# A change to a kernel

A Trainium2 kernel in Tile. Each change is traced through the code before it is run; then its result is given, and at the end why.

## The inputs

From the reference program:

~~~python
D_MODEL = 1024
BATCH = 1
SEQ = 1024
DEPTH = 1
DEC_BATCH = 1
DEC_SEQ = 32
PAST_LEN = 512
CHUNK = 64
CONV_W = 4
D_LRU = D_MODEL
LRU_HEADS = 8
LRU_BLOCK = D_LRU // LRU_HEADS
LRU_C = 8.0
D_SSD = D_MODEL
SSD_HEADS = 16
SSD_HEAD_DIM = D_SSD // SSD_HEADS
SSD_GROUPS = 2
SSD_HPG = SSD_HEADS // SSD_GROUPS
SSD_STATE = 128
D_XBC = D_SSD + 2 * SSD_GROUPS * SSD_STATE
D_MIX = D_LRU + D_SSD
IN_COLS = 2 * D_LRU + D_XBC + D_SSD + SSD_HEADS
EPS = 1e-6
kernel_name = "hawk_ssd_parallel_streaming_encoder_step"
_drawn_inputs = setup_inputs
def setup_inputs(seed: int = 0) -> dict:
    key = jax.random.key(seed)
    ks = jax.random.split(key, 32)
    nrm = lambda k, s, sc: jax.random.normal(k, s, jnp.float32) * sc
    a0 = jax.random.uniform(ks[20], (DEPTH, D_LRU), jnp.float32, 0.9, 0.999)
    dt0 = jnp.exp(jax.random.uniform(ks[21], (DEPTH, SSD_HEADS), jnp.float32,
                                     np.log(1e-3), np.log(1e-1)))
    return {
        'x_prompt': nrm(ks[0], (BATCH, SEQ, D_MODEL), 1.0),
        'x_sample': nrm(ks[1], (DEC_BATCH, DEC_SEQ, D_MODEL), 1.0),
        'c_prompt': nrm(ks[2], (BATCH, D_MODEL), 1.0),
        'c_sample': nrm(ks[3], (DEC_BATCH, D_MODEL), 1.0),
        'state_lru_conv': nrm(ks[4], (DEPTH, DEC_BATCH, CONV_W - 1, D_LRU), 1.0),
        'state_lru_h': nrm(ks[5], (DEPTH, DEC_BATCH, D_LRU), 1.0),
        'state_ssd_conv': nrm(ks[6], (DEPTH, DEC_BATCH, CONV_W - 1, D_XBC), 1.0),
        'state_ssd': nrm(ks[7], (DEPTH, DEC_BATCH, SSD_GROUPS, SSD_HPG, SSD_HEAD_DIM, SSD_STATE), 0.1),
        'norm_g': 1.0 + nrm(ks[8], (DEPTH, D_MODEL), 0.02),
        'w_ada': nrm(ks[9], (DEPTH, D_MODEL, 3 * D_MODEL), 0.5 * D_MODEL ** -0.5),
        'b_ada': nrm(ks[10], (DEPTH, 3 * D_MODEL), 0.01),
        'w_in': nrm(ks[11], (DEPTH, D_MODEL, IN_COLS), D_MODEL ** -0.5),
        'lru_conv_w': nrm(ks[12], (DEPTH, CONV_W, D_LRU), CONV_W ** -0.5),
        'lru_conv_b': nrm(ks[13], (DEPTH, D_LRU), 0.01),
        'lru_w_a': nrm(ks[14], (DEPTH, LRU_HEADS, LRU_BLOCK, LRU_BLOCK), LRU_BLOCK ** -0.5),
        'lru_b_a': nrm(ks[15], (DEPTH, D_LRU), 0.01),
        'lru_w_x': nrm(ks[16], (DEPTH, LRU_HEADS, LRU_BLOCK, LRU_BLOCK), LRU_BLOCK ** -0.5),
        'lru_b_x': nrm(ks[17], (DEPTH, D_LRU), 0.01),
        'lru_lambda': jnp.log(a0) - jnp.log1p(-a0),
        'ssd_conv_w': nrm(ks[18], (DEPTH, CONV_W, D_XBC), CONV_W ** -0.5),
        'ssd_conv_b': nrm(ks[19], (DEPTH, D_XBC), 0.01),
        'ssd_dt_bias': dt0 + jnp.log(-jnp.expm1(-dt0)),
        'ssd_a_log': jnp.log(jax.random.uniform(ks[22], (DEPTH, SSD_HEADS), jnp.float32, 1.0, 16.0)),
        'ssd_d': 1.0 + nrm(ks[23], (DEPTH, SSD_HEADS), 0.1),
        'ssd_norm_g': 1.0 + nrm(ks[24], (DEPTH, D_SSD), 0.02),
        'w_out': nrm(ks[25], (DEPTH, D_MIX, D_MODEL), D_MIX ** -0.5),
        'final_norm_g': 1.0 + nrm(ks[26], (D_MODEL,), 0.02),
    }
def setup_inputs(seed=0):
    import zlib
    import numpy as np
    out = dict(_drawn_inputs(seed))
    spreads = {}
    factors = {'lru_b_a': 26.518,
     'lru_b_x': 8.0,
     'ssd_conv_b': 3.297,
     'ssd_d': 8.0,
     'ssd_norm_g': 27.243,
     'final_norm_g': 7.664}
    for name, (base, spread) in spreads.items():
        noise = np.random.default_rng([zlib.crc32(name.encode()), seed]).standard_normal(out[name].shape)
        drawn = base * np.exp(spread * noise) if base else spread * noise
        out[name] = __import__('jax').numpy.asarray(drawn.astype(out[name].dtype))
    for name, factor in factors.items():
        out[name] = (out[name] * factor).astype(out[name].dtype)
    return out
~~~

## The kernel

This version passes the check below. Parts that the changes do not touch are left out, as marked.

~~~python
from contextlib import ExitStack
import concourse.bass as bass
import concourse.tile as tile
from concourse import mybir
from concourse._compat import with_exitstack
from concourse.masks import make_identity
F32 = mybir.dt.float32
F32R = mybir.dt.float32r
AF = mybir.ActivationFunctionType
OP = mybir.AluOpType
D = 1024
T = 1024
TS = 32
KT = 8
Q = 128
NCH = 8
TW = 1060
S0 = 1028
HW = 1058
RAW = TW + 3
EPS = 1e-6
BLK = ((0, 384), (384, 384), (768, 290))
OBLK = ((0, 384), (384, 384), (768, 292))
OW = 384
P_NG, P_BADA, P_LCW, P_LCB = 0, 8, 32, 64
P_BA, P_BX, P_LAM = 72, 80, 88
P_SCW, P_SCB, P_SD, P_SNG, P_FG = 96, 144, 156, 164, 172
P_LH, P_LCS, P_SCS = 180, 188, 212
P_DTB, P_ALOG = 248, 264
NPAR = 280
WARM = 8
@with_exitstack
def encoder_step(ctx: ExitStack, tc: tile.TileContext, a, o):
    nc = tc.nc
    PS = bass.MemoryType.PSUM
    left = tc.using_default_side("left")
    ctx.enter_context(left)
    const = ctx.enter_context(tc.tile_pool(name="const", bufs=1))
    wpool = ctx.enter_context(tc.tile_pool(name="wpool", bufs=2))
    psum = ctx.enter_context(tc.tile_pool(name="psum", bufs=4, space=PS))
    dram = ctx.enter_context(tc.tile_pool(name="dram", bufs=1, space=bass.MemoryType.DRAM))
    dma = nc.sync.dma_start
    def pbank(shape, name, tag="g"):
        return psum.tile(shape, F32, name=name, tag=tag)
    cT = const.tile([128, KT, 2], F32, name="cT")
    par = const.tile([128, NPAR], F32, name="par")
    def pc(base, i=0, n=1):
        return par[:, base + i:base + i + n]
    ident = const.tile([128, 128], F32, name="ident")
    ones = const.tile([128, 160], F32, name="ones")
    eps = const.tile([128, 1], F32, name="eps")
    ge = const.tile([128, 128], F32, name="ge")
    sel = const.tile([4, 2], F32, name="sel")
    def fetch_unit(src):
        raw = wpool.tile([128, KT, 128], F32, name="wraw", tag="wraw", bufs=3)
        dma(raw, src)
        return raw
    def split_unit(raw, pool=None, tag="", eng=nc.vector):
        hi = (pool or wpool).tile([128, KT, 128], F32R, name="whi", tag="whi" + tag, bufs=1 if pool else 3)
        nc.scalar.copy(hi, raw)
        lo = (pool or wpool).tile([128, KT, 128], F32R, name="wlo", tag="wlo" + tag, bufs=1 if pool else 3)
        eng.tensor_sub(lo, raw, hi.bitcast(F32))
        return hi, lo
    def load_unit(src):
        return split_unit(fetch_unit(src))
    sc = const.tile([128, KT, 2], F32, name="sc")
    cst = const.tile([128, KT, 4], F32R, name="cst")
    Acol = const.tile([128, KT, 2], F32, name="Acol")
    gate = const.tile([128, KT, 2], F32, name="gate")
    b1 = const.tile([128, KT], F32, name="b1")
    def ada_split(ps, w):
        for kk in range(KT):
            nc.tensor.matmul(ps, lhsT=cst[:, kk, :], rhs=w[0][:, kk, :], start=(kk == 0), stop=False)
            nc.tensor.matmul(ps, lhsT=cst[:, kk, :], rhs=w[1][:, kk, :], start=False, stop=(kk == KT - 1))
    def ada_columns(row, r, k0, n):
        pcol = pbank([128, n, 2], "ada_c")
        for i in range(n):
            nc.tensor.matmul(pcol[:, i, :], lhsT=row[0:r, (k0 + i) * 128:(k0 + i + 1) * 128], rhs=sel[0:r],
                             start=True, stop=True)
        return pcol
    with tc.using_default_side("right"):
        rpool = ctx.enter_context(tc.tile_pool(name="rpool", bufs=1))
    hpool_cm = tc.tile_pool(name="hpool", bufs=1)
    hpool = hpool_cm.__enter__()
    hhi = hpool.tile([128, KT, HW], F32R, name="hhi")
    hlo = hpool.tile([128, KT, HW], F32R, name="hlo")
    cpool_cm = tc.tile_pool(name="cpool", bufs=1)
    cpool = cpool_cm.__enter__()
    st_cm = tc.tile_pool(name="startup", bufs=1)
# ... lines 90 to 92 left out
    xrs = st.tile([128, 9], F32, name="xrs")
    def load_x(i):
        if i < 7:
            xtok[i] = st.tile([128, D], F32, name=f"xtok{i}")
        else:
            xtok[i] = cpool.tile([128, D], F32, name=f"xtok{i}", tag="u", bufs=2)
        dma(xtok[i][0:xtiles[i][1]], xtiles[i][0])
    def stat_x(i):
        r = xtiles[i][1]
        rs = xrs[0:r, i:i + 1]
        junk = cpool.tile([128, D], F32, name="junk", tag="zs", bufs=1)
        nc.scalar.activation(junk[0:r], xtok[i][0:r], AF.Square, accum_out=rs)
        nc.scalar.activation(rs, rs, AF.Sqrt, scale=1.0 / D, bias=eps[0:r])
    def norm_x(i):
        r = xtiles[i][1]
        rs = xrs[0:r, i:i + 1]
        nc.vector.reciprocal(rs, rs)
        nc.vector.tensor_scalar(xtok[i][0:r], xtok[i][0:r], rs, None, op0=OP.mult)
    def h_tile(g, k):
        c0 = BLK[g][0]
# ... lines 113 to 118 left out
        parts = [(0, off, 0)] if g < 2 else [(0, 256, 0), (256, 288, 1)]
        for (s, e, w) in parts:
            sl = slice(c0 + s, c0 + e)
            nc.scalar.activation(hhi[:, k, sl], ps[:, s:e], AF.Copy, scale=Acol[:, k, w:w + 1])
            nc.vector.scalar_tensor_tensor(hlo[:, k, sl], ps[:, s:e], Acol[:, k, w:w + 1],
                                           hhi[:, k, sl].bitcast(F32), op0=OP.mult, op1=OP.subtract)
    def mm_part(out, w, b, kk):
        hi, lo = w
        c0, n = BLK[b]
        hh = hhi[:, kk, c0:c0 + n]
        hl = hlo[:, kk, c0:c0 + n]
        nc.tensor.matmul(out, lhsT=hi[:, kk, :], rhs=hh, start=(kk == 0), stop=False)
        nc.tensor.matmul(out, lhsT=hi[:, kk, :], rhs=hl, start=False, stop=False)
        nc.tensor.matmul(out, lhsT=lo[:, kk, :], rhs=hh, start=False, stop=(kk == KT - 1))
    def mm_block(out, w, b):
        for kk in range(KT):
            mm_part(out, w, b, kk)
    EV = {0: ((0, 384, 0, 0),), 1: ((0, 384, 384, 0),), 2: ((0, 256, 768, 0), (256, 288, S0, 1))}
    def evacuate(dst, off, func, banks, P, order):
        sb = wpool.tile([128, 2], F32, name="sb", tag="sb", bufs=3)
        nc.vector.tensor_copy(sb[0:P], banks[2][0:P, 288:290])
        for b in order:
            for (s, e, d, w) in EV[b]:
                nc.scalar.activation(dst[0:P, off + d:off + d + e - s], banks[b][0:P, s:e], func,
                                     bias=sb[0:P, w:w + 1])
    def project(w, order=(2, 0, 1), banks=None):
        banks = dict(banks or {})
        for b in order:
            if b not in banks:
                banks[b] = pbank([128, BLK[b][1]], f"pj{b}", tag="main")
                mm_block(banks[b], w, b)
        return banks
    wdt = st.tile([128, KT, 16], F32, name="wdt")
    wd = st.tile([128, KT, 48], F32R, name="wd")
    dtp = st.tile([48, TW], F32, name="dtp")
    dsb = st.tile([48, 2], F32, name="dsb")
    srow = st.tile([4, D], F32, name="srow", tag="srow", bufs=1)
    shift = st.tile([128, KT, 2], F32, name="shift")
    bk_b0, bk_b1 = {}, {}
    def dt_part(pd, b, kk):
        c0, n = BLK[b]
        nc.tensor.matmul(pd, lhsT=wd[:, kk, :], rhs=hhi[:, kk, c0:c0 + n], start=(kk == 0), stop=False)
        nc.tensor.matmul(pd, lhsT=wd[:, kk, :], rhs=hlo[:, kk, c0:c0 + n], start=False, stop=(kk == KT - 1))
    def dt_out(pd, b):
        for (s, e, d, w) in EV[b]:
            nc.scalar.copy(dtp[:, d:d + e - s], pd[:, s:e])
    with tc.manual_schedule():
# ... lines 166 to 179 left out
        nc.vector.tensor_scalar(b1, pc(P_BADA, 8, 8), 1.0, None, op0=OP.add)
        def scale_columns(k):
            pcol = ada_columns(srow, 2, k, 4)
            ac = Acol[:, k:k + 4, :]
            nc.vector.tensor_add(ac, pcol, b1[:, k:k + 4, None].to_broadcast([128, 4, 2]))
            nc.vector.tensor_mul(ac, ac, pc(P_NG, k, 4)[:, :, None].to_broadcast([128, 4, 2]))
        for u in range(KT):
            raw = st.tile([128, KT, 128], F32, name="sraw", tag="sraw", bufs=4)
# ... lines 188 to 209 left out
        def sh_fetch():
            if len(shr) < len(seq):
                shr.append(fetch_unit(seq[len(shr)]))
        def sh_split(u):
            q = u if u < 5 else u + 1
            shw[u] = split_unit(shr[q], eng=nc.gpsimd if u % 3 == 0 else nc.vector)
            sh_fetch()
        def sh_mm(u):
            shp[u] = pbank([4, 128], "ada_s")
            ada_split(shp[u], shw.pop(u))
        def sh_row(u):
            nc.vector.tensor_copy(hrow[:, u * 128:(u + 1) * 128], shp.pop(u))
# ... lines 222 to 242 left out
        hrow = st.tile([4, D], F32, name="hrow", tag="srow", bufs=1)
# ... lines 244 to 296 left out
        for kk in range(KT):
# ... lines 298 to 304 left out
    dtv = const.tile([128, 9, 16], F32, name="dtv")
    nc.gpsimd.memset(dtv, -1.0e4)
    pt = pbank([128, 9, 48], "dtT")
    for c in range(9):
        t0, L = (c * 128, 128) if c < 8 else (S0, TS)
        nc.tensor.transpose(pt[0:L, c, :], dtp[:, t0:t0 + L], ident[0:48, 0:48])
    for (L, c0, n) in ((128, 0, 8), (32, 8, 1)):
# ... lines 312 to 314 left out
    dt_tm = const.tile([128, 9, 16], F32, name="dt_tm")
    w_tm = const.tile([128, 9, 16], F32, name="w_tm")
    dec_bc = const.tile([128, 10, 16], F32, name="dec_bc")
    sp8 = const.tile([128, 8], F32, name="sp8")
    sp8n = const.tile([128, 8], F32, name="sp8n")
    sp16n = const.tile([128, 8], F32, name="sp16n")
    dA_d = dram.tile([16, TW], F32, name="dA_d")
    E_d = dram.tile([16, TW], F32, name="E_d")
    cso = const.tile([128, 20, 2, 3], F32, name="cso")
    def to_raw(banks, unit, state, order=(2, 0, 1)):
        raw = cpool.tile([128, RAW], F32, name="raw", tag="raw", bufs=2)
        nc.gpsimd.memset(raw[:, 0:3], 0.0)
        nc.gpsimd.memset(raw[:, 1027:1028], 0.0)
        nc.gpsimd.tensor_copy(raw[:, 1028:1031], state)
        evacuate(raw, 3, AF.Identity, banks, 128, order)
        nc.gpsimd.tensor_copy(cso[:, unit, 0, :], raw[:, 1024:1027])
        nc.gpsimd.tensor_copy(cso[:, unit, 1, :], raw[:, 1060:1063])
        return raw
    def ssd_raw(banks, t, order=(2, 0, 1)):
        return to_raw(banks, 8 + t, par[:, P_SCS + 3 * t:P_SCS + 3 * t + 3], order)
    def lru_raw(banks, t):
        return to_raw(banks, t, par[:, P_LCS + 3 * t:P_LCS + 3 * t + 3])
    def conv(raw, wcol, bcol):
        u = cpool.tile([128, TW], F32, name="u", tag="u", bufs=2)
        nc.scalar.activation(u, raw[:, 3:3 + TW], AF.Identity, scale=wcol(3), bias=bcol)
        for k in range(3):
            nc.vector.scalar_tensor_tensor(u, raw[:, k:k + TW], wcol(k), u, op0=OP.mult, op1=OP.add)
        return u
    def ssd_conv(raw, t):
        return conv(raw, lambda k: pc(P_SCW, 12 * k + t), pc(P_SCB, t))
    ss_cm = tc.tile_pool(name="ssdc", bufs=1)
    st_cm.__exit__(None, None, None)
    scn = ss_cm.__enter__()
    CT = scn.tile([128, 2, TW], F32, name="CT")
    CBm = scn.tile([128, 2, TW], F32, name="CBm")
    B_tm = scn.tile([128, 2, 9, 128], F32, name="B_tm")
    mask = scn.tile([128, TW], F32, name="mask")
    nc.gpsimd.memset(mask, 1.0)
    nc.gpsimd.affine_select(out=mask[:, 0:T], in_=mask[:, 0:T], pattern=[[0, 8], [1, 128]],
                            compare_op=OP.is_gt, fill=0.0, base=0, channel_multiplier=-1)
    nc.gpsimd.affine_select(out=mask[:, S0:TW], in_=mask[:, S0:TW], pattern=[[1, 32]],
                            compare_op=OP.is_gt, fill=0.0, base=0, channel_multiplier=-1)
    nc.gpsimd.memset(CBm[:, :, T:TW], 0.0)
    yz_d = dram.tile([8, 128, TW], F32, name="yz_d")
    tw_cm = tc.tile_pool(name="ssdw", bufs=1)
    tw = tw_cm.__enter__()
    def softplus(buf, out, v, w):
        t1, t2, t3 = (buf[:, i * w:(i + 1) * w] for i in range(3))
        nc.scalar.activation(t1, v, AF.Abs)
        nc.scalar.activation(t1, t1, AF.Exp, scale=-1.0)
        nc.vector.tensor_scalar(t2, t1, 2.0, None, op0=OP.add)
        nc.vector.reciprocal(t2, t2)
        nc.vector.tensor_mul(t1, t1, t2)
        nc.vector.tensor_mul(t2, t1, t1)
        nc.vector.tensor_scalar(t3, t2, 1.0 / 17, 1.0 / 15, op0=OP.mult, op1=OP.add)
        for d in (13, 11, 9, 7, 5, 3, 1):
            nc.vector.tensor_mul(t3, t3, t2)
            nc.vector.tensor_scalar(t3, t3, 1.0 / d, None, op0=OP.add)
        nc.vector.scalar_tensor_tensor(t3, t1, 2.0, t3, op0=OP.mult, op1=OP.mult)
        nc.vector.scalar_tensor_tensor(out, v, 0.0, t3, op0=OP.max, op1=OP.add)
    def dt_chain():
        buf = tw.tile([128, TW], F32, name="dtbuf", tag="y", bufs=1)
        flat = [t.rearrange("p c h -> p (c h)") for t in (dt_tm, w_tm, dtv)]
        softplus(buf, flat[0], flat[2], 144)
        nega = buf[:, 0:16]
        nc.scalar.activation(nega, pc(P_ALOG, 0, 16), AF.Exp)
        nc.vector.tensor_scalar(nega, nega, -1.0, None, op0=OP.mult)
        dA = buf[:, 144:288]
        nc.vector.tensor_mul(dA.rearrange("p (c h) -> p c h", h=16), dt_tm, nega[:, None, :].to_broadcast([128, 9, 16]))
        ps = pbank([128, 2, 144], "cs")
        nc.tensor.matmul(ps[:, 0, :], lhsT=ge, rhs=dA, start=True, stop=True)
        nc.tensor.matmul(ps[:, 1, :], lhsT=ones[:, 0:128], rhs=dA, start=True, stop=True)
        Ee = buf[:, 288:432]
        cs = buf[:, 432:576]
# ... lines 389 to 392 left out
        nc.vector.tensor_mul(flat[1], cs, flat[0])
        nc.gpsimd.memset(dec_bc, 0.0)
        nc.scalar.activation(dec_bc[:, 1:8, :].rearrange("p c h -> p (c h)"), ps[:, 1, 16:128], AF.Exp)
        nc.scalar.activation(dec_bc[:, 9, :], ps[:, 1, 128:144], AF.Exp)
        rows = tw.tile([128, TW], F32, name="dtrows", tag="E", bufs=1)
        nc.gpsimd.memset(rows[:, 0:328], 0.0)
        for i, (t, dst) in enumerate(((dA, dA_d), (Ee, E_d))):
            o0 = 164 * i
            pt = pbank([128, 160], "dtT2")
            nc.tensor.transpose(pt[:, 0:128], t[:, 0:128], ident)
            nc.tensor.transpose(pt[0:16, 128:160], t[0:32, 128:144], ident[0:32, 0:32])
            nc.vector.tensor_copy(rows[:, o0:o0 + 128], pt[:, 0:128])
            nc.vector.tensor_copy(rows[0:16, o0 + 132:o0 + 164], pt[0:16, 128:160])
            for c in range(NCH):
                dma(dst[:, c * 128:(c + 1) * 128], rows[c * 16:(c + 1) * 16, o0:o0 + 128])
            dma(dst[:, T:TW], rows[0:16, o0 + 128:o0 + 164])
        lamn = tw.tile([128, 32], F32, name="lamn", tag="lamn", bufs=1)
        nc.vector.tensor_scalar(lamn[:, 0:8], pc(P_LAM, 0, 8), -1.0, None, op0=OP.mult)
        softplus(lamn[:, 8:32], sp8, lamn[:, 0:8], 8)
        nc.vector.tensor_scalar(sp8, sp8, 8.0, None, op0=OP.mult)
        nc.vector.tensor_scalar(sp8n, sp8, -1.0, None, op0=OP.mult)
        nc.vector.tensor_scalar(sp16n, sp8, -2.0, None, op0=OP.mult)
    def chunk_cols(c):
        return (c * Q, Q) if c < NCH else (S0, TS)
    BT = {}
    def b_post(g, banks, order):
        u = ssd_conv(ssd_raw(banks, 8 + g, order), 8 + g)
        bt = tw.tile([128, TW], F32, name="bt", tag="M", bufs=2)
        nc.scalar.activation(bt, u, AF.Silu)
        BT[g] = bt
        for cs_ in (range(0, 4), range(4, 8), range(8, 9)):
            n = len(cs_)
            pt = pbank([128, n, 128], "bT")
            for i, c in enumerate(cs_):
                c0, L = chunk_cols(c)
                nc.tensor.transpose(pt[0:L, i, :], bt[:, c0:c0 + L], ident)
            nc.scalar.copy(B_tm[0:L, g, cs_[0]:cs_[0] + n, :], pt[0:L])
    def c_post(g, banks):
        u = ssd_conv(ssd_raw(banks, 10 + g), 10 + g)
        nc.scalar.activation(CT[:, g, :], u, AF.Silu)
        for cs_ in (range(0, 4), range(4, 8), range(8, 9)):
            n = len(cs_)
            L = chunk_cols(cs_[0])[1]
            pt = pbank([128, n, L], "cb")
            for i, c in enumerate(cs_):
                c0, L = chunk_cols(c)
                nc.tensor.matmul(pt[0:L, i, :], lhsT=BT[g][:, c0:c0 + L], rhs=CT[:, g, c0:c0 + L],
                                 start=True, stop=True)
            c0 = chunk_cols(cs_[0])[0]
            dst = CBm[0:L, g, c0:c0 + n * L].rearrange("p (c l) -> p c l", l=L)
            nc.vector.tensor_mul(dst, pt[0:L], ge[0:L, None, 0:L].to_broadcast([L, n, L]))
    b_post(0, bk_b0, (0, 1, 2))
    b_post(1, project(wB1, (2, 0, 1), bk_b1), (0, 2, 1))
    dt_chain()
    for g in range(2):
        w = load_unit(a["w_in"][26 + g])
        c_post(g, project(w))
    ssqs = {}
    batches = (range(0, 4), range(4, 8), range(8, 9))
    def ssd_chain(j, bx):
        g = j // 4
        E = tw.tile([128, TW], F32, name="E", tag="E", bufs=1)
        for h in range(2):
            dma(E[64 * h:64 * h + 64, :], E_d[2 * j + h:2 * j + h + 1, :].to_broadcast([64, TW]))
        st0 = tw.tile([128, 128], F32, name="st0", tag="st0", bufs=2)
        dma(st0, a["s_ssd"][j])
        Ms = []
        for h in range(2):
            M = tw.tile([128, TW], F32, name="M", tag="M", bufs=2)
            dma(M, dA_d[2 * j + h:2 * j + h + 1, :].to_broadcast([128, TW]))
            nc.vector.tensor_tensor_scan(M, M, mask, 0.0, op0=OP.add, op1=OP.mult)
            nc.scalar.activation(M, M, AF.Exp)
            nc.vector.tensor_mul(M, M, CBm[:, g, :])
            Ms.append(M)
        xs = ssd_conv(bx, j)
        nc.scalar.activation(xs, xs, AF.Silu)
        xdt = tw.tile([128, 9, 2, 64], F32, name="xdt", tag="xdt", bufs=1)
        xw = tw.tile([128, 9, 2, 64], F32, name="xw", tag="xw", bufs=1)
        dS = tw.tile([128, 128, 10], F32, name="dS", tag="dS", bufs=1)
        dk = tw.tile([128, 128, 10], F32, name="dk", tag="dk", bufs=1)
        nc.gpsimd.tensor_copy(dS[:, :, 8], st0)
        nc.scalar.copy(dk.rearrange("p (h q) c -> p h q c", h=2),
                       dec_bc[:, :, 2 * j:2 * j + 2].rearrange("p c h -> p h c")[:, :, None, :]
                       .to_broadcast([128, 2, 64, 10]))
        for cs_ in batches:
            n = len(cs_)
            c0 = cs_[0]
            pt = pbank([128, n, 2, 64], "xsT")
            for i, c in enumerate(cs_):
                t0, L = chunk_cols(c)
                nc.tensor.transpose(pt[0:L, i].rearrange("p h q -> p (h q)"), xs[:, t0:t0 + L], ident)
            for (dst, tab) in ((xdt, dt_tm), (xw, w_tm)):
                nc.vector.tensor_mul(dst[0:L, c0:c0 + n], pt[0:L],
                                     tab[0:L, c0:c0 + n, 2 * j:2 * j + 2, None].to_broadcast([L, n, 2, 64]))
            pd = pbank([128, n, 128], "dS")
            for i, c in enumerate(cs_):
                nc.tensor.matmul(pd[:, i, :], lhsT=B_tm[0:L, g, c, :],
                                 rhs=xw[0:L, c].rearrange("p h q -> p (h q)"), start=True, stop=True)
            e0 = c0 if c0 < 8 else 9
            nc.scalar.copy(dS[:, :, e0:e0 + n].rearrange("p q c -> p c q"), pd)
        stt = dS
        nc.vector.tensor_tensor_scan(stt.rearrange("p q c -> p (q c)"), dk.rearrange("p q c -> p (q c)"),
                                     dS.rearrange("p q c -> p (q c)"), 0.0, op0=OP.mult, op1=OP.add)
        sfin = tw.tile([128, 2, 128], F32, name="sfin", tag="sfin", bufs=2)
        nc.gpsimd.tensor_copy(sfin[:, 0, :], stt[:, :, 7])
        nc.gpsimd.tensor_copy(sfin[:, 1, :], stt[:, :, 9])
        dma(o["new_ssd"][j], sfin)
        return xs, xdt, stt, Ms, E
    def ssd_out(j, xs, xdt, stt, Ms, E):
        g = j // 4
        y = tw.tile([128, TW], F32, name="y", tag="y", bufs=1)
        nc.gpsimd.memset(y[:, T:S0], 0.0)
        for cs_ in batches:
            t0, L = chunk_cols(cs_[0])
            n = len(cs_)
            yd = pbank([128, n, L], "yd")
            for i, c in enumerate(cs_):
                c0, L = chunk_cols(c)
                for h in range(2):
                    nc.tensor.matmul(yd[64 * h:64 * h + 64, i, :], lhsT=xdt[0:L, c, h, :],
                                     rhs=Ms[h][0:L, c0:c0 + L], start=True, stop=True)
            sl = slice(t0, t0 + n * L)
            nc.vector.scalar_tensor_tensor(y[:, sl], xs[:, sl], pc(P_SD, j), yd.rearrange("p c l -> p (c l)"),
                                           op0=OP.mult, op1=OP.add)
            prev = [c for c in cs_ if c > 0]
            yo = pbank([128, len(prev), L], "yo")
            for i, c in enumerate(prev):
                c0, L = chunk_cols(c)
                e = c - 1 if c < 8 else 8
                nc.tensor.matmul(yo[:, i, :], lhsT=stt[:, :, e], rhs=CT[:, g, c0:c0 + L], start=True, stop=True)
            sl = slice(chunk_cols(prev[0])[0], t0 + n * L)
            yf = yo.rearrange("p c l -> p (c l)")
            nc.vector.tensor_mul(yf, yf, E[:, sl])
            nc.vector.tensor_add(y[:, sl], y[:, sl], yf)
        return y
    def ssd_z(bz):
        zs = cpool.tile([128, TW], F32, name="zs", tag="zs", bufs=1)
        nc.gpsimd.memset(zs[:, T:S0], 0.0)
        evacuate(zs, 0, AF.Silu, bz, 128, (2, 0, 1))
        return zs
    def ssd_gate(j, y, zs):
        g = j // 4
        nc.vector.tensor_mul(y, y, zs)
        dma(yz_d[j], y)
        if j % 4 == 0:
            ssqs[g] = rpool.tile([128, TW], F32, name="ssq", tag="ssq", bufs=1)
            nc.scalar.activation(ssqs[g], y, AF.Square)
        else:
            nc.scalar.activation(zs, y, AF.Square)
            nc.vector.tensor_add(ssqs[g], ssqs[g], zs)
    rstd_d = dram.tile([2, TW], F32, name="rstd_d")
    def group_rstd(g):
        r1 = cpool.tile([1, TW], F32, name="r1", tag="zs", bufs=1)
        for (c0, n) in OBLK:
            ps = pbank([1, n], "gs")
            nc.tensor.matmul(ps, lhsT=ones[:, 0:1], rhs=ssqs[g][:, c0:c0 + n], start=True, stop=True)
            nc.scalar.activation(r1[:, c0:c0 + n], ps, AF.Sqrt, scale=1.0 / 512, bias=eps[0:1])
        s1 = dram.tile([1, TW], F32, name=f"std_d{g}")
        dma(s1, r1)
        q = cpool.tile([106, 10], F32, name="q10", tag="q10", bufs=1)
        dma(q, s1.rearrange("u (p f) -> (u p) f", f=10))
        nc.vector.reciprocal(q, q)
        dma(rstd_d[g:g + 1, :].rearrange("u (p f) -> (u p) f", f=10), q)
    gate_rows = {}
    def gate_row(k):
        ps = pbank([4, 128], "ada_s")
        ada_split(ps, load_unit(a["w_ada"][16 + k]))
        gate_rows[k] = wpool.tile([4, 128], F32, name="ada_row", tag="ada_row", bufs=2)
        nc.vector.tensor_copy(gate_rows[k], ps)
    def gate_column(k):
        pcol = ada_columns(gate_rows.pop(k), 4, 0, 1)
        nc.vector.tensor_scalar(gate[:, k, :], pcol[:, 0, :], pc(P_BADA, 16 + k), None, op0=OP.add)
    bx = ssd_raw(project(load_unit(a["w_in"][16])), 0)
    for j in range(8):
        parts = ssd_chain(j, bx)
        if j == 5:
            group_rstd(0)
        if j:
            ssd_gate(j - 1, y, zs)
        y = ssd_out(j, *parts)
        if j:
            gate_column(j - 1)
        bx = project(load_unit(a["w_in"][17 + j if j < 7 else 0]))
        bx = ssd_raw(bx, j + 1) if j < 7 else lru_raw(bx, 0)
        zs = ssd_z(project(load_unit(a["w_in"][28 + j])))
        gate_row(j)
    ssd_gate(7, y, zs)
    tw_cm.__exit__(None, None, None)
    ss_cm.__exit__(None, None, None)
    with tc.using_default_side("right"):
        ypool = ctx.enter_context(tc.tile_pool(name="ypool", bufs=1))
        y_lru = ypool.tile([128, KT, TW], F32, name="y_lru")
    nh = const.tile([128, 2, 8], F32, name="nh")
    lr_cm = tc.tile_pool(name="lru", bufs=1)
    lr = lr_cm.__enter__()
    LB = ((0, 354), (354, 354), (708, 352))
    def lru_chain(j, bx):
        wg = lr.tile([128, 256], F32, name="wg", tag="wg", bufs=1)
        dma(wg, a["w_gates"][j])
        gh = lr.tile([128, 256], F32R, name="gh", tag="gh", bufs=1)
        nc.scalar.copy(gh, wg)
        gl = lr.tile([128, 256], F32R, name="gl", tag="gl", bufs=1)
        nc.vector.tensor_sub(gl, wg, gh.bitcast(F32))
        u = conv(bx, lambda k: pc(P_LCW, 8 * k + j), pc(P_LCB, j))
        uh = lr.tile([128, TW], F32R, name="uh", tag="uh")
        nc.scalar.copy(uh, u)
        ul = lr.tile([128, TW], F32R, name="ul", tag="ul")
        nc.vector.tensor_sub(ul, u, uh.bitcast(F32))
        r = lr.tile([128, TW], F32, name="r", tag="r")
        ig = lr.tile([128, TW], F32, name="ig", tag="ig")
        for (w0, dst, bcol) in ((0, r, pc(P_BA, j)), (128, ig, pc(P_BX, j))):
            for (c0, n) in LB:
                ps = pbank([128, n], "gt")
                nc.tensor.matmul(ps, lhsT=gh[:, w0:w0 + 128], rhs=uh[:, c0:c0 + n], start=True, stop=False)
                nc.tensor.matmul(ps, lhsT=gh[:, w0:w0 + 128], rhs=ul[:, c0:c0 + n], start=False, stop=False)
                nc.tensor.matmul(ps, lhsT=gl[:, w0:w0 + 128], rhs=uh[:, c0:c0 + n], start=False, stop=True)
                nc.scalar.activation(dst[:, c0:c0 + n], ps, AF.Sigmoid, bias=bcol)
        at = lr.tile([128, TW], F32, name="at", tag="at")
        nc.scalar.activation(at, r, AF.Exp, scale=sp8n[:, j:j + 1])
        a2 = lr.tile([128, TW], F32, name="a2", tag="a2")
        nc.scalar.activation(a2, r, AF.Exp, scale=sp16n[:, j:j + 1])
        nc.scalar.activation(r, r, AF.Tanh, scale=sp8[:, j:j + 1])
        nc.vector.scalar_tensor_tensor(r, a2, 1.0, r, op0=OP.add, op1=OP.mult)
        nc.scalar.activation(r, r, AF.Sqrt)
        nc.vector.memset(r[:, 0:1], 1.0)
        nc.vector.tensor_mul(ig, ig, u)
        nc.vector.tensor_mul(ig, ig, r)
        h = lr.tile([128, TW], F32, name="h", tag="h")
        nc.vector.tensor_tensor_scan(h[:, 0:S0], at[:, 0:S0], ig[:, 0:S0], 0.0, op0=OP.mult, op1=OP.add)
        nc.vector.tensor_tensor_scan(h[:, S0:TW], at[:, S0:TW], ig[:, S0:TW], pc(P_LH, j),
                                     op0=OP.mult, op1=OP.add)
        nc.gpsimd.tensor_copy(nh[:, 0, j:j + 1], h[:, 1023:1024])
        nc.gpsimd.tensor_copy(nh[:, 1, j:j + 1], h[:, 1059:1060])
        return h
    for j in range(8):
        h = lru_chain(j, bx)
        if j == 1:
            group_rstd(1)
            gate_column(7)
        if j < 7:
            bx = lru_raw(project(load_unit(a["w_in"][j + 1])), j + 1)
        bg = project(load_unit(a["w_in"][8 + j]))
        yj = y_lru[:, j, :]
        nc.gpsimd.memset(yj[:, T:S0], 0.0)
        evacuate(yj, 0, AF.Silu, bg, 128, (2, 0, 1))
        nc.vector.tensor_mul(yj, yj, h)
    dma(o["new_conv"], cso)
    dma(o["new_h"], nh)
    lr_cm.__exit__(None, None, None)
    cpool_cm.__exit__(None, None, None)
    hpool_cm.__exit__(None, None, None)
    opa = ctx.enter_context(tc.tile_pool(name="opa", bufs=1))
    op = ctx.enter_context(tc.tile_pool(name="outp", bufs=1))
    for bi, (c0, n) in enumerate(OBLK):
        yh, yl = ((opa if bi % 2 == 0 else op).tile([128, 16, OW], F32R, name=f"y{i}", tag=f"y{i}") for i in "hl")
        rb = (ypool if bi == 0 else op).tile([128, 2, OW], F32, name="rb", tag="rb", bufs=1)
        for g in range(2):
            dma(rb[:, g, 0:n], rstd_d[g:g + 1, c0:c0 + n].to_broadcast([128, n]))
        for k in list(range(8, 16)) + list(range(8)):
            if k >= 8:
                src = ypool.tile([128, OW], F32, name="yz", tag="yz", bufs=2)[:, 0:n]
                dma(src, yz_d[k - 8, :, c0:c0 + n])
                nc.vector.scalar_tensor_tensor(src, src, pc(P_SNG, k - 8), rb[:, (k - 8) // 4, 0:n],
                                               op0=OP.mult, op1=OP.mult)
            else:
                src = y_lru[:, k, c0:c0 + n]
            nc.scalar.copy(yh[:, k, 0:n], src)
            eng = nc.gpsimd if bi == 0 and k < 7 else nc.vector
            eng.tensor_sub(yl[:, k, 0:n], src, yh[:, k, 0:n].bitcast(F32))
        ot = op.tile([128, KT, OW], F32, name="ot", tag="ot", bufs=1)
        scr = rpool.tile([128, TW], F32, name="scr", tag="ssq", bufs=1)
        acc = scr[:, 0:OW]
        rs = scr[:, OW:2 * OW]
        def out_mm(ps, w, half, ks):
            for kk in ks:
                k = half * 8 + kk
                first = half == 1 and kk == 0
                last = half == 0 and kk == KT - 1
                nc.tensor.matmul(ps, lhsT=w[0][:, kk, :], rhs=yh[:, k, 0:n], start=first, stop=False)
                nc.tensor.matmul(ps, lhsT=w[0][:, kk, :], rhs=yl[:, k, 0:n], start=False, stop=False)
                nc.tensor.matmul(ps, lhsT=w[1][:, kk, :], rhs=yh[:, k, 0:n], start=False, stop=last)
        def out_post(d, ps):
            xr = op.tile([128, OW], F32, name="xr", tag="xr", bufs=2)
            dma(xr[:, 0:n], a["xT"][d * 128:(d + 1) * 128, c0:c0 + n])
            m = min(n, S0 - c0)
            nc.vector.scalar_tensor_tensor(ot[:, d, 0:m], ps[:, 0:m], gate[:, d, 0:1], xr[:, 0:m],
# ... lines 679 to 684 left out
            else:
                sq = op.tile([128, OW], F32, name="osq", tag="osq", bufs=1)
                nc.scalar.activation(sq[:, 0:n], ot[:, d, 0:n], AF.Square)
                nc.vector.tensor_add(acc[:, 0:n], acc[:, 0:n], sq[:, 0:n])
        d0 = 0
        if bi == 0:
            pss = [pbank([128, n], "mix", tag="main") for d in range(2)]
            for d in range(2):
                out_mm(pss[d], load_unit(a["w_out"][d, 1]), 1, range(KT))
            ws = []
            for d in range(2):
                ws.append(load_unit(a["w_out"][d, 0]))
                out_mm(pss[d], ws[d], 0, range(KT - 1))
            for d in range(2):
                out_mm(pss[d], ws[d], 0, (KT - 1,))
                out_post(d, pss[d])
            d0 = 2
        for d in range(d0, KT):
            ps = pbank([128, n], "mix", tag="main")
            for half in (1, 0):
                out_mm(ps, load_unit(a["w_out"][d, half]), half, range(KT))
            out_post(d, ps)
        ps = pbank([128, n], "fs")
        nc.tensor.matmul(ps, lhsT=ones[:, 0:128], rhs=acc[:, 0:n], start=True, stop=True)
        nc.scalar.activation(rs[:, 0:n], ps, AF.Sqrt, scale=1.0 / D, bias=eps)
        nc.vector.reciprocal(rs[:, 0:n], rs[:, 0:n])
        for d in range(KT):
            nc.vector.scalar_tensor_tensor(ot[:, d, 0:n], ot[:, d, 0:n], pc(P_FG, d), rs[:, 0:n],
                                           op0=OP.mult, op1=OP.mult)
            dma(o["yT"][d * 128:(d + 1) * 128, c0:c0 + n], ot[:, d, 0:n])
_TC = {"schedule_with_timeline_sim": True}
def _lay_out(i):
    import numpy as np
    f = {k: np.asarray(v) for k, v in i.items()}
    a = {}
    def cols(v):
        return v.reshape(-1, 128).T
    def units(w):
        k, n = w.shape
        return w.reshape(k // 1024, 8, 128, n // 128, 128).transpose(3, 0, 2, 1, 4)
    a["cT"] = np.stack([f["c_prompt"][0].reshape(8, 128).T, f["c_sample"][0].reshape(8, 128).T], axis=-1)
    a["par"] = np.concatenate(
        [cols(f["norm_g"][0]), cols(f["b_ada"][0])]
        + [cols(f["lru_conv_w"][0, k]) for k in range(4)]
        + [cols(f[n][0]) for n in ("lru_conv_b", "lru_b_a", "lru_b_x", "lru_lambda")]
        + [cols(f["ssd_conv_w"][0, k]) for k in range(4)]
        + [cols(f["ssd_conv_b"][0]), cols(np.repeat(f["ssd_d"][0], 64)), cols(f["ssd_norm_g"][0]),
           cols(f["final_norm_g"]), cols(f["state_lru_h"][0, 0])]
        + [f["state_lru_conv"][0, 0].reshape(3, 8, 128).transpose(2, 1, 0).reshape(128, 24),
           f["state_ssd_conv"][0, 0].reshape(3, 12, 128).transpose(2, 1, 0).reshape(128, 36),
           np.tile(f["ssd_dt_bias"], (128, 1)), np.tile(f["ssd_a_log"], (128, 1))], axis=1)
    a["x_prompt"] = f["x_prompt"][0]
    a["x_sample"] = f["x_sample"][0]
    xT = np.zeros((1024, TW), f["x_prompt"].dtype)
    xT[:, 0:T] = f["x_prompt"][0].T
    xT[:, S0:TW] = f["x_sample"][0].T
    a["xT"] = xT
    a["w_ada"] = units(f["w_ada"][0])[:, 0]
    a["w_in"] = units(f["w_in"][0][:, 0:4608])[:, 0]
    a["w_dt"] = f["w_in"][0][:, 4608:4624].reshape(8, 128, 16).transpose(1, 0, 2)
    a["w_out"] = units(f["w_out"][0])
    a["w_gates"] = np.concatenate([f["lru_w_a"][0], f["lru_w_x"][0]], axis=-1)
    a["s_ssd"] = f["state_ssd"][0, 0].reshape(8, 128, 128).transpose(0, 2, 1)
    return {k: np.ascontiguousarray(v) for k, v in a.items()}
_OUTS = {"yT": (1024, TW), "new_ssd": (8, 128, 2, 128), "new_conv": (128, 20, 2, 3), "new_h": (128, 2, 8)}
def _unpack(r):
    import numpy as np
    yT, ns, ncv, nh = r["yT"], r["new_ssd"], r["new_conv"], r["new_h"]
    def c(v):
        return np.ascontiguousarray(v)
    out = [c(yT[:, 0:T].T)[None], c(yT[:, S0:TW].T)[None]]
    for s in range(2):
        lc = ncv[:, 0:8, s, :].transpose(2, 1, 0).reshape(1, 1, 3, 1024)
# ... lines 758 to 760 left out
        out += [c(lc), c(lh), c(sc), c(sn)]
    return tuple(out)
def kernel(**inputs):
    import numpy as _np
# ... lines 765 to 767 left out
    from concourse.bass_utils import run_bass_kernel_spmd as _run
    nc = _bacc.Bacc("TRN2", target_bir_lowering=False, num_devices=1)
    arrays, a, o = {}, {}, {}
    for name, v in _lay_out(inputs).items():
        arrays[f"in_{name}_dram"] = v
        a[name] = nc.dram_tensor(f"in_{name}_dram", v.shape, _mybir.dt.from_np(v.dtype), kind="ExternalInput").ap()
    for name, shape in _OUTS.items():
        o[name] = nc.dram_tensor(f"out_{name}_dram", shape, F32, kind="ExternalOutput").ap()
    with _tile.TileContext(nc, **_TC) as tc:
        encoder_step(tc, a, o)
    r = _run(nc, [arrays], core_ids=[0])
    return _unpack({name: _np.asarray(r.results[0][f"out_{name}_dram"]) for name in _OUTS})
~~~

## The check

Each version is built for the chip and then run in the instruction-level simulator with its race detector on. The run must end, and the outputs must be finite and agree with the reference within bounds. A version can fail by a data race, a semaphore race, a deadlock, NaN or inf, wrong values, a read of memory that it has not written, or a refusal by the build. The simulator fills memory that was never written with NaN and refuses most reads of bytes that still belong to an earlier tile. Tile gives a tile its slot at its first write; tiles of one tag take their slots in the order in which the code first writes them, while other ready work may be reordered; a deadlock over slots is found when the kernel is built.

## Change 1, to the kernel above

~~~diff
--- before.py
+++ after.py
@@ -449,25 +449,38 @@
         c_post(g, project(w))
     ssqs = {}
     batches = (range(0, 4), range(4, 8), range(8, 9))
-    def ssd_chain(j, bx):
-        g = j // 4
+    def ssd_decay(j):
         E = tw.tile([128, TW], F32, name="E", tag="E", bufs=1)
         for h in range(2):
             dma(E[64 * h:64 * h + 64, :], E_d[2 * j + h:2 * j + h + 1, :].to_broadcast([64, TW]))
-        st0 = tw.tile([128, 128], F32, name="st0", tag="st0", bufs=2)
-        dma(st0, a["s_ssd"][j])
         Ms = []
         for h in range(2):
             M = tw.tile([128, TW], F32, name="M", tag="M", bufs=2)
             dma(M, dA_d[2 * j + h:2 * j + h + 1, :].to_broadcast([128, TW]))
             nc.vector.tensor_tensor_scan(M, M, mask, 0.0, op0=OP.add, op1=OP.mult)
+            Ms.append(M)
+        for M in Ms:
             nc.scalar.activation(M, M, AF.Exp)
-            nc.vector.tensor_mul(M, M, CBm[:, g, :])
-            Ms.append(M)
-        xs = ssd_conv(bx, j)
-        nc.scalar.activation(xs, xs, AF.Silu)
+            nc.vector.tensor_mul(M, M, CBm[:, j // 4, :])
+        return Ms, E
+    def ssd_tokens(j, xs):
         xdt = tw.tile([128, 9, 2, 64], F32, name="xdt", tag="xdt", bufs=1)
         xw = tw.tile([128, 9, 2, 64], F32, name="xw", tag="xw", bufs=1)
+        for cs_ in batches:
+            n = len(cs_)
+            c0 = cs_[0]
+            pt = pbank([128, n, 2, 64], "xsT")
+            for i, c in enumerate(cs_):
+                t0, L = chunk_cols(c)
+                nc.tensor.transpose(pt[0:L, i].rearrange("p h q -> p (h q)"), xs[:, t0:t0 + L], ident)
+            for (dst, tab) in ((xw, w_tm), (xdt, dt_tm)):
+                nc.vector.tensor_mul(dst[0:L, c0:c0 + n], pt[0:L],
+                                     tab[0:L, c0:c0 + n, 2 * j:2 * j + 2, None].to_broadcast([L, n, 2, 64]))
+        return xdt, xw
+    def ssd_states(j, xw):
+        g = j // 4
+        st0 = tw.tile([128, 128], F32, name="st0", tag="st0", bufs=2)
+        dma(st0, a["s_ssd"][j])
         dS = tw.tile([128, 128, 10], F32, name="dS", tag="dS", bufs=1)
         dk = tw.tile([128, 128, 10], F32, name="dk", tag="dk", bufs=1)
         nc.gpsimd.tensor_copy(dS[:, :, 8], st0)
@@ -476,30 +489,21 @@
                        .to_broadcast([128, 2, 64, 10]))
         for cs_ in batches:
             n = len(cs_)
-            c0 = cs_[0]
-            pt = pbank([128, n, 2, 64], "xsT")
-            for i, c in enumerate(cs_):
-                t0, L = chunk_cols(c)
-                nc.tensor.transpose(pt[0:L, i].rearrange("p h q -> p (h q)"), xs[:, t0:t0 + L], ident)
-            for (dst, tab) in ((xdt, dt_tm), (xw, w_tm)):
-                nc.vector.tensor_mul(dst[0:L, c0:c0 + n], pt[0:L],
-                                     tab[0:L, c0:c0 + n, 2 * j:2 * j + 2, None].to_broadcast([L, n, 2, 64]))
             pd = pbank([128, n, 128], "dS")
             for i, c in enumerate(cs_):
+                L = chunk_cols(c)[1]
                 nc.tensor.matmul(pd[:, i, :], lhsT=B_tm[0:L, g, c, :],
                                  rhs=xw[0:L, c].rearrange("p h q -> p (h q)"), start=True, stop=True)
-            e0 = c0 if c0 < 8 else 9
+            e0 = cs_[0] if cs_[0] < 8 else 9
             nc.scalar.copy(dS[:, :, e0:e0 + n].rearrange("p q c -> p c q"), pd)
-        stt = dS
-        nc.vector.tensor_tensor_scan(stt.rearrange("p q c -> p (q c)"), dk.rearrange("p q c -> p (q c)"),
+        nc.vector.tensor_tensor_scan(dS.rearrange("p q c -> p (q c)"), dk.rearrange("p q c -> p (q c)"),
                                      dS.rearrange("p q c -> p (q c)"), 0.0, op0=OP.mult, op1=OP.add)
         sfin = tw.tile([128, 2, 128], F32, name="sfin", tag="sfin", bufs=2)
-        nc.gpsimd.tensor_copy(sfin[:, 0, :], stt[:, :, 7])
-        nc.gpsimd.tensor_copy(sfin[:, 1, :], stt[:, :, 9])
+        nc.gpsimd.tensor_copy(sfin[:, 0, :], dS[:, :, 7])
+        nc.gpsimd.tensor_copy(sfin[:, 1, :], dS[:, :, 9])
         dma(o["new_ssd"][j], sfin)
-        return xs, xdt, stt, Ms, E
-    def ssd_out(j, xs, xdt, stt, Ms, E):
-        g = j // 4
+        return dS
+    def ssd_diag(j, xs, xdt, Ms):
         y = tw.tile([128, TW], F32, name="y", tag="y", bufs=1)
         nc.gpsimd.memset(y[:, T:S0], 0.0)
         for cs_ in batches:
@@ -514,17 +518,20 @@
             sl = slice(t0, t0 + n * L)
             nc.vector.scalar_tensor_tensor(y[:, sl], xs[:, sl], pc(P_SD, j), yd.rearrange("p c l -> p (c l)"),
                                            op0=OP.mult, op1=OP.add)
+        return y
+    def ssd_off(j, y, stt, E):
+        for cs_ in batches:
             prev = [c for c in cs_ if c > 0]
+            t0, L = chunk_cols(prev[0])
             yo = pbank([128, len(prev), L], "yo")
             for i, c in enumerate(prev):
                 c0, L = chunk_cols(c)
                 e = c - 1 if c < 8 else 8
-                nc.tensor.matmul(yo[:, i, :], lhsT=stt[:, :, e], rhs=CT[:, g, c0:c0 + L], start=True, stop=True)
-            sl = slice(chunk_cols(prev[0])[0], t0 + n * L)
+                nc.tensor.matmul(yo[:, i, :], lhsT=stt[:, :, e], rhs=CT[:, j // 4, c0:c0 + L], start=True, stop=True)
+            sl = slice(t0, t0 + len(prev) * L)
             yf = yo.rearrange("p c l -> p (c l)")
             nc.vector.tensor_mul(yf, yf, E[:, sl])
             nc.vector.tensor_add(y[:, sl], y[:, sl], yf)
-        return y
     def ssd_z(bz):
         zs = cpool.tile([128, TW], F32, name="zs", tag="zs", bufs=1)
         nc.gpsimd.memset(zs[:, T:S0], 0.0)
@@ -562,21 +569,45 @@
     def gate_column(k):
         pcol = ada_columns(gate_rows.pop(k), 4, 0, 1)
         nc.vector.tensor_scalar(gate[:, k, :], pcol[:, 0, :], pc(P_BADA, 16 + k), None, op0=OP.add)
-    bx = ssd_raw(project(load_unit(a["w_in"][16])), 0)
+    def ssd_x(j, raw):
+        u = ssd_conv(raw, j)
+        nc.scalar.activation(u, u, AF.Silu)
+        return u
+    def begin(w, banks, b):
+        banks[b] = pbank([128, BLK[b][1]], f"pj{b}", tag="main")
+        mm_block(banks[b], w, b)
+    xs = ssd_x(0, ssd_raw(project(load_unit(a["w_in"][16])), 0))
+    gate_row(0)
+    xdt, xw = ssd_tokens(0, xs)
+    Ms, E = ssd_decay(0)
+    stt = ssd_states(0, xw)
     for j in range(8):
-        parts = ssd_chain(j, bx)
-        if j == 5:
+        y = ssd_diag(j, xs, xdt, Ms)
+        wx = load_unit(a["w_in"][17 + j if j < 7 else 0])
+        banks = {}
+        begin(wx, banks, 2)
+        ssd_off(j, y, stt, E)
+        banks = project(wx, (2, 0, 1), banks)
+        if j < 7:
+            xs = ssd_x(j + 1, ssd_raw(banks, j + 1))
+        else:
+            bx = lru_raw(banks, 0)
+        wz = load_unit(a["w_in"][28 + j])
+        banks = {}
+        begin(wz, banks, 2)
+        if j == 4:
             group_rstd(0)
-        if j:
-            ssd_gate(j - 1, y, zs)
-        y = ssd_out(j, *parts)
-        if j:
-            gate_column(j - 1)
-        bx = project(load_unit(a["w_in"][17 + j if j < 7 else 0]))
-        bx = ssd_raw(bx, j + 1) if j < 7 else lru_raw(bx, 0)
-        zs = ssd_z(project(load_unit(a["w_in"][28 + j])))
-        gate_row(j)
-    ssd_gate(7, y, zs)
+        begin(wz, banks, 0)
+        gate_column(j)
+        if j < 7:
+            xdt, xw = ssd_tokens(j + 1, xs)
+        begin(wz, banks, 1)
+        zs = ssd_z(banks)
+        if j < 7:
+            gate_row(j + 1)
+            Ms, E = ssd_decay(j + 1)
+            stt = ssd_states(j + 1, xw)
+        ssd_gate(j, y, zs)
     tw_cm.__exit__(None, None, None)
     ss_cm.__exit__(None, None, None)
     with tc.using_default_side("right"):
@@ -586,18 +617,20 @@
     lr_cm = tc.tile_pool(name="lru", bufs=1)
     lr = lr_cm.__enter__()
     LB = ((0, 354), (354, 354), (708, 352))
-    def lru_chain(j, bx):
+    def lru_in(j, bx):
+        u = conv(bx, lambda k: pc(P_LCW, 8 * k + j), pc(P_LCB, j))
+        uh = lr.tile([128, TW], F32R, name="uh", tag="uh")
+        nc.scalar.copy(uh, u)
+        ul = lr.tile([128, TW], F32R, name="ul", tag="ul")
+        nc.vector.tensor_sub(ul, u, uh.bitcast(F32))
         wg = lr.tile([128, 256], F32, name="wg", tag="wg", bufs=1)
         dma(wg, a["w_gates"][j])
         gh = lr.tile([128, 256], F32R, name="gh", tag="gh", bufs=1)
         nc.scalar.copy(gh, wg)
         gl = lr.tile([128, 256], F32R, name="gl", tag="gl", bufs=1)
         nc.vector.tensor_sub(gl, wg, gh.bitcast(F32))
-        u = conv(bx, lambda k: pc(P_LCW, 8 * k + j), pc(P_LCB, j))
-        uh = lr.tile([128, TW], F32R, name="uh", tag="uh")
-        nc.scalar.copy(uh, u)
-        ul = lr.tile([128, TW], F32R, name="ul", tag="ul")
-        nc.vector.tensor_sub(ul, u, uh.bitcast(F32))
+        return u, uh, ul, gh, gl
+    def lru_gates(j, u, uh, ul, gh, gl):
         r = lr.tile([128, TW], F32, name="r", tag="r")
         ig = lr.tile([128, TW], F32, name="ig", tag="ig")
         for (w0, dst, bcol) in ((0, r, pc(P_BA, j)), (128, ig, pc(P_BX, j))):
@@ -607,6 +640,8 @@
                 nc.tensor.matmul(ps, lhsT=gh[:, w0:w0 + 128], rhs=ul[:, c0:c0 + n], start=False, stop=False)
                 nc.tensor.matmul(ps, lhsT=gl[:, w0:w0 + 128], rhs=uh[:, c0:c0 + n], start=False, stop=True)
                 nc.scalar.activation(dst[:, c0:c0 + n], ps, AF.Sigmoid, bias=bcol)
+        return r, ig
+    def lru_scan(j, u, r, ig):
         at = lr.tile([128, TW], F32, name="at", tag="at")
         nc.scalar.activation(at, r, AF.Exp, scale=sp8n[:, j:j + 1])
         a2 = lr.tile([128, TW], F32, name="a2", tag="a2")
@@ -624,13 +659,17 @@
         nc.gpsimd.tensor_copy(nh[:, 0, j:j + 1], h[:, 1023:1024])
         nc.gpsimd.tensor_copy(nh[:, 1, j:j + 1], h[:, 1059:1060])
         return h
+    ins = lru_in(0, bx)
     for j in range(8):
-        h = lru_chain(j, bx)
+        gates = lru_gates(j, *ins)
+        u = ins[0]
+        if j < 7:
+            bx = lru_raw(project(load_unit(a["w_in"][j + 1])), j + 1)
+        h = lru_scan(j, u, *gates)
         if j == 1:
             group_rstd(1)
-            gate_column(7)
         if j < 7:
-            bx = lru_raw(project(load_unit(a["w_in"][j + 1])), j + 1)
+            ins = lru_in(j + 1, bx)
         bg = project(load_unit(a["w_in"][8 + j]))
         yj = y_lru[:, j, :]
         nc.gpsimd.memset(yj[:, T:S0], 0.0)
@@ -689,8 +728,10 @@
         d0 = 0
         if bi == 0:
             pss = [pbank([128, n], "mix", tag="main") for d in range(2)]
-            for d in range(2):
-                out_mm(pss[d], load_unit(a["w_out"][d, 1]), 1, range(KT))
+            ws = [load_unit(a["w_out"][d, 1]) for d in range(2)]
+            for kk in range(KT):
+                for d in range(2):
+                    out_mm(pss[d], ws[d], 1, (kk,))
             ws = []
             for d in range(2):
                 ws.append(load_unit(a["w_out"][d, 0]))
@@ -712,7 +753,7 @@
             nc.vector.scalar_tensor_tensor(ot[:, d, 0:n], ot[:, d, 0:n], pc(P_FG, d), rs[:, 0:n],
                                            op0=OP.mult, op1=OP.mult)
             dma(o["yT"][d * 128:(d + 1) * 128, c0:c0 + n], ot[:, d, 0:n])
-_TC = {"schedule_with_timeline_sim": True}
+_TC = {"schedule_with_timeline_sim": False}
 def _lay_out(i):
     import numpy as np
     f = {k: np.asarray(v) for k, v in i.items()}
~~~

### Trace

1. Hunks in order.
 - `ssd_chain` is split. `ssd_decay` (tags E, M) scans both heads before the Exp and mask multiplies. `ssd_tokens` takes xdt, xw and PSUM "xsT", and now writes xw before xdt.
 - `ssd_states` takes st0, dS, dk, sfin and PSUM "dS", and drops the alias `stt`.
 - `ssd_out` is split into `ssd_diag` (tag y, "yd") and `ssd_off` ("yo", E, CT), with a rewritten slice `sl`.
 - The SSD driver loop is rotated by one stage. New names are `ssd_x` and `begin`, and the gate rows, gate columns and `group_rstd(0)` move.
 - `lru_chain` becomes `lru_in`, `lru_gates` and `lru_scan`. Its loop is rotated and `gate_column(7)` leaves it.
 - In the first output block, two PSUM groups are interleaved by `kk`.
 - `_TC` turns `schedule_with_timeline_sim` to False.

2. `ssd_decay`: do both heads still get their own tile? M has bufs=2. Head 0 and head 1 take the two slots, each is DMA-filled and scanned, and both are appended to `Ms`. The second loop, `for M in Ms:`, applies Exp and then `CBm[:, j // 4, :]`. The index equals the old `g`, and each tile sees scan, Exp, multiply in the old order. Before j=0 the M slots held the `bt` tiles, last read in `c_post`, which is earlier code. E held `rows`, last read by the DMAs of `dt_chain`; part of that function is left out, but those DMAs are printed. Equivalent.

3. `ssd_tokens`: batches 0-3 and 4-7 have L=128, and batch 8 has L=32. `pt` is [128, 4, 2, 64], which is 512 fp32 or 2048 bytes, one bank. The leftover `L` used by the two multiplies is the batch's length. The tuple now pairs `(xw, w_tm), (xdt, dt_tm)`, so each destination keeps its table. Rows 32-127 of chunk 8 stay unwritten; the readers `xw[0:L, c]` and `xdt[0:L, c, h, :]` stop at L=32. Nothing unwritten is read.

4. `ssd_states`: who fills the ten columns of dS before the scan? The batches give `e0` = 0, 4 and 9, covering 0-3, 4-7 and 9; column 8 is `nc.gpsimd.tensor_copy(dS[:, :, 8], st0)`. All ten are written, and `dk` is written whole. `g` is defined locally and L comes from `chunk_cols(c)[1]`. The function returns dS after the in-place scan, which is what `stt` named before.

5. `ssd_off` slices. Batch 0: prev is 1, 2, 3, t0=128, end 128+384=512; before, 128 to 0+512. Batch 1: 512 to 1024, as before. Batch 2: 1028 to 1060. `yo` has 384, 512 and 32 columns, matching `sl` each time. State index e is 0, 1, 2, then 3 to 6, then 8. `y` columns 1024-1027 come from the memset in `ssd_diag`, and `y[:, sl]` was written by `ssd_diag` in full before `ssd_off` adds. In `ssd_diag` the dropped `g` has no remaining use. The numbers agree with the old code.

6. SSD loop, trip j=0. The prologue makes xs(0), gate_row(0), xdt(0), xw(0), Ms(0), E(0) and stt(0). `ssd_diag(0)` reads xs, xdt and Ms, `ssd_off(0)` reads stt and E. Only afterwards does the code write xs(1), xdt(1), xw(1), Ms(1), E(1) and dS(1). Could a bufs=1 tag ask for its slot while its holder still has a reader later in code? By tag: xdt's last reader is `ssd_diag(0)`; xw's is `ssd_states(0)`; E and dS end in `ssd_off(0)`, dS also in its sfin copies; M ends in `ssd_diag(0)`. y(0) is read last by `ssd_gate(0)` at the foot of the trip, and y(1) starts in the next trip. Every predecessor ends earlier in code than its successor's first write, so no slot cycle arises.

7. Tags in cpool. "u" has two slots: xs(j+1) is written after the last read of xs(j). "raw" has two, in the SSD loop each read by the conv straight after, except `lru_raw(banks, 0)` at j=7, which waits for `lru_in(0, bx)` with no other raw between. "zs" has one: zs(j) ends in `ssd_gate(j)`. At j=4 `group_rstd(0)` takes r1 on "zs" between zs(3) and zs(4). Each is closed before the next.

8. Is `ssqs[0]` complete and still alive at j=4? `ssd_gate(3)` ends trip 3, so j = 0 to 3 are summed. `ssd_gate(4)`, which first writes `ssqs[1]` in the single "ssq" slot, ends trip 4 after `group_rstd(0)`. `ssqs[1]` is finished by `ssd_gate(7)` and read by `group_rstd(1)` in the LRU loop before `scr` takes the slot. Order holds.

9. PSUM "main" has four slots. In a trip, x takes three; `begin(wz, banks, 2)` takes the fourth; `begin(wz, banks, 0)` needs an x bank, and `ssd_raw` or `lru_raw` evacuated all three earlier in code. `project(wx, (2, 0, 1), banks)` copies the dict and skips block 2. `ssd_z(banks)` gets 0, 1 and 2. Tag "g" tiles are each consumed near their production. Weight slots number three per whi and wlo: wx ends before wz's use ends, and gate_row's unit is the next. No tile needs a slot held by a later reader.

10. Gates: `gate_column(j)` pops row j. Row 0 is from the prologue, row j+1 from trip j, so row 7 is written at j=6 and popped at j=7. All eight columns exist before `out_post` reads `gate[:, d, 0:1]`; part of `out_post` is left out.

11. LRU loop. uh, ul, gh and gl (one slot each) of j+1 are written in `lru_in(j+1)`, after `lru_gates(j)`. r and ig end in `lru_scan(j)`; h(j) ends in the final multiply of trip j. `u = ins[0]` is saved before `ins` is replaced. At j=7 no `lru_in` runs, and none is needed. The bodies are otherwise moved whole, except that in `lru_in` the conv, uh and ul now come before wg, gh and gl.

12. Output block 0: the two groups are interleaved, and could one `start` clear the other's bits? The Trainium skill's PSUM page says a first matmul clears its whole 2 KiB bank in the quadrants it writes. `pss[0]` and `pss[1]` are separate [128, 384] tiles, each in its own padded bank. `start` is at half 1, kk 0; `stop` at half 0, kk 7. Two units are held, then `ws` is rebound; the third slot serves the next unit and the first is free after kk=7. Sums are the same.

13. Operands: every moved instruction keeps its engine and memory; GpSimd still touches only SBUF, and tile shapes per tag are unchanged, so space does not grow. The `_TC` switch alters scheduling, whose builder effect is not printed; dependencies among tiles remain tracked, and steps 6 to 11 show slots satisfiable in code order.

14. No fault has been found. The riskiest new access is xdt(j+1), written amid the z projection into a single slot; it is closed by `y = ssd_diag(j, xs, xdt, Ms)` standing at the head of the trip. The remaining doubt is the scheduler switch. The forecast is a pass.

Verdict before the run: it passes the check (chance of passing: 84 in 100).

### Result

The version passed the check.

## Why change 1 passed

A near version deadlocked:

~~~text
DeadlockException: Deadlock detected!
Tile y_3114 (needed by I-3115, InstMemset from kernel.py::508) is waiting for a slot of tag 'y' (without tag= or offset=, a tile's tag is its name) of pool 'ssdw' (bufs=1); all of that tag's slots are held by y_2792.
Tile dS_3424 (needed by I-3426, InstTensorCopy from kernel.py::486) is waiting for a slot of tag 'dS' (without tag= or offset=, a tile's tag is its name) of pool 'ssdw' (bufs=1); all of that tag's slots are held by dS_3086.
Tile E_3409 (needed by I-3410, InstDMACopy from kernel.py::455) is waiting for a slot of tag 'E' (without tag= or offset=, a tile's tag is its name) of pool 'ssdw' (bufs=1); all of that tag's slots are held by E_3071.
[cut]
~~~

From that version to this one:

~~~diff
--- before.py
+++ after.py
@@ -596,4 +596,6 @@
         banks = {}
         begin(wz, banks, 2)
+        if j == 4:
+            group_rstd(0)
         begin(wz, banks, 0)
         gate_column(j)
@@ -602,6 +604,4 @@
         begin(wz, banks, 1)
         zs = ssd_z(banks)
-        if j == 5:
-            group_rstd(0)
         if j < 7:
             gate_row(j + 1)
@@ -754,5 +754,5 @@
                                            op0=OP.mult, op1=OP.mult)
             dma(o["yT"][d * 128:(d + 1) * 128, c0:c0 + n], ot[:, d, 0:n])
-_TC = {"schedule_with_timeline_sim": True}
+_TC = {"schedule_with_timeline_sim": False}
 def _lay_out(i):
     import numpy as np
~~~

It holds because `if j == 4:` calls `group_rstd(0)` before `ssd_gate(4, y, zs)`. That gate first writes `ssqs[1]` into the single "ssq" slot, so `ssqs[0]` must have had its last reader by then. r1 also takes the one "zs" slot between zs(3), already gated, and zs(4).

The near version called it under `if j == 5:`, after `zs = ssd_z(banks)`. There `ssqs[1]`, in trip 4's gate, waits for `ssqs[0]`, whose matmuls stand in trip 5. The waiting Square still reads y(4), so y(5) gets no slot: likely the message's `y_3114` held by `y_2792`. Without y(5), `ssd_gate(5)` cannot free zs(5), and r1 queues behind zs(5). The "gs" banks also follow yd(5) and yo(5) in tag "g", whose readers need y(5). `E_3409` and `dS_3424` likely wait on tiles that the stalled `ssd_off` must read.

The rule comes from the code's `bufs=1` and the check's first-write order per tag. The printed part of the message shows y, dS and E; the ssq and zs links are read from the code. The diff also sets `_TC` to False, but the cycle rests on slots and on code order within each tag, not on that switch. The original kernel called it at j == 5 safely, because `ssd_gate(j - 1, y, zs)` followed.

On a chip. No chip run of this version is shown, and a pass in the simulator leaves that open.

The trace in hindsight. Step 8 decided it: `ssd_gate(4)` "ends trip 4 after `group_rstd(0)`", so `ssqs[0]` is read before `ssqs[1]` asks for the slot. Step 7 adds the other half, r1 "between zs(3) and zs(4)". Step 14 called xdt(j+1) the riskiest access; the near version shows that the tighter place was the one in step 8. The pass settles the doubt in step 13 about the `_TC` switch, which rested on unprinted builder behaviour, for this build only. Steps 2 and 10 touched `dt_chain` and `out_post`, both partly left out, and the result contradicts neither.

To carry over. When a loop is rotated and a consumer call moves, check for every one-slot tag that the old tile's last reader stands before the next tile's first write or, where it stands after it, does not depend on that write, directly or through other tiles, including scratch tiles inside the called helper that share a tag, such as r1 on "zs".
